# A change to a kernel

A Trainium2 kernel in Tile for eight cores. Each change is traced through the code before it is run; then its result is given, and at the end why.

## The inputs

From the reference program:

~~~python
D_MODEL = 1024
BATCH = 1
SEQ = 512
DEPTH = 2
HEAD_DIM = 64
SWA_HEADS = 6
SWA_KV_HEADS = 2
SWA_GROUP = SWA_HEADS // SWA_KV_HEADS
SWA_WINDOW = 128
DIL_WINDOWS = (128, 512, 2048)
DIL_RATES = (1, 4, 16)
DIL_GROUPS = 3
DIL_HEADS_PER_GROUP = 2
DIL_HEADS = DIL_GROUPS * DIL_HEADS_PER_GROUP
MEM_HEADS = 4
MEM_LEN = 256
N_BUCKETS = 32
MAX_DISTANCE = 2048
SELF_HEADS = SWA_HEADS + DIL_HEADS
FFN_DIM = 2816
BLOCK = 128
N_BRANCH = 3
N_SANDWICH = 6
EPS = 1e-6
A_Q = SWA_HEADS * HEAD_DIM
A_KV = SWA_KV_HEADS * HEAD_DIM
B_W = DIL_HEADS * HEAD_DIM
C_W = MEM_HEADS * HEAD_DIM
P_IN = A_Q + 2 * A_KV + 3 * B_W + C_W
kernel_name = "hybrid_swa_dilated_memory_macaron_block"
_drawn_inputs = setup_float32
def setup_float32(seed: int = 0) -> dict:
    key = jax.random.key(0)
    ks = jax.random.split(key, 20)
    f32 = jnp.float32
    def nrm(k, shape, fan_in):
        return jax.random.normal(k, shape, f32) * (fan_in ** -0.5)
    return {
        "x": jax.random.normal(ks[0], (BATCH, SEQ, D_MODEL), f32),
        "mem": jax.random.normal(ks[1], (BATCH, MEM_LEN, D_MODEL), f32),
        "rel_bias": 0.5 * jax.random.normal(ks[2], (N_BUCKETS, SELF_HEADS), f32),
        "norm_gain": 1.0 + 0.05 * jax.random.normal(ks[3], (DEPTH, N_SANDWICH, D_MODEL), f32),
        "mem_norm_gain": 1.0 + 0.05 * jax.random.normal(ks[4], (DEPTH, D_MODEL), f32),
        "w_ffn1_in": nrm(ks[5], (DEPTH, D_MODEL, 2 * FFN_DIM), D_MODEL),
        "w_ffn1_out": nrm(ks[6], (DEPTH, FFN_DIM, D_MODEL), FFN_DIM),
        "w_in": nrm(ks[7], (DEPTH, D_MODEL, P_IN), D_MODEL),
        "sinks": 0.5 * jax.random.normal(ks[8], (DEPTH, SWA_HEADS), f32),
        "w_mem_kv": nrm(ks[9], (DEPTH, D_MODEL, 2 * C_W), D_MODEL),
        "w_gate": nrm(ks[10], (DEPTH, D_MODEL, N_BRANCH * D_MODEL), D_MODEL),
        "b_gate": 0.01 * jax.random.normal(ks[11], (DEPTH, N_BRANCH, D_MODEL), f32),
        "w_br_a": nrm(ks[12], (DEPTH, A_Q, D_MODEL), A_Q),
        "w_br_b": nrm(ks[13], (DEPTH, B_W, D_MODEL), B_W),
        "w_br_c": nrm(ks[14], (DEPTH, C_W, D_MODEL), C_W),
        "w_o": nrm(ks[15], (DEPTH, D_MODEL, D_MODEL), D_MODEL),
        "w_ffn2_in": nrm(ks[16], (DEPTH, D_MODEL, 2 * FFN_DIM), D_MODEL),
        "w_ffn2_out": nrm(ks[17], (DEPTH, FFN_DIM, D_MODEL), FFN_DIM),
    }
def setup_float32(seed=0):
    import zlib
    import numpy as np
    out = dict(_drawn_inputs(seed))
    spreads = {}
    factors = {'sinks': 5.46, 'b_gate': 8.0}
    for name, (base, spread) in spreads.items():
        noise = np.random.default_rng([zlib.crc32(name.encode()), seed]).standard_normal(out[name].shape)
        drawn = base * np.exp(spread * noise) if base else spread * noise
        out[name] = __import__('jax').numpy.asarray(drawn.astype(out[name].dtype))
    for name, factor in factors.items():
        out[name] = (out[name] * factor).astype(out[name].dtype)
    return out
def setup_inputs():
    return {k: jnp.asarray(v).astype(jnp.bfloat16) for k, v in setup_float32(0).items()}
~~~

## The kernel

This version passes the check below. Parts that the changes do not touch are left out, as marked.

~~~python
import numpy as np
from contextlib import ExitStack
from concourse import mybir, bass
BF = mybir.dt.bfloat16
F32 = mybir.dt.float32
ALU = mybir.AluOpType
ACT = mybir.ActivationFunctionType
AX = mybir.AxisListType
EPS = 1e-6
NEG = -1e30
RG = [list(range(8))]
H = 352
MT = [(0, 128), (128, 128), (256, 96)]
DEPTH = 2
TOP, LEN = 511, 1024
def input_shard_spec():
    A = ("core_a", "core_b", "hbm")
    return {
        "w_ffn1_out": (None, A, None),
        "w_ffn2_out": (None, A, None),
        "w_gate": (None, None, A),
# ... lines 22 to 27 stand in the diff
    large = max_exact + (np.log(d / np.float32(max_exact)) / np.float32(np.log(2048 / max_exact))
                         * np.float32(16)).astype(np.int32)
    large = np.minimum(large, 31)
    return np.where(dist < max_exact, dist, large)
def _onehot(valid):
    oh = np.zeros((33, LEN), np.float32)
    for u in range(LEN):
# ... lines 35 to 40 left out
def _consts():
# ... lines 42 to 48 left out
    ], axis=1).astype(bf)
    idx = np.arange(128)
    ident = np.eye(128, dtype=np.float32)
    flip = np.zeros((128, 128), np.float32)
# ... lines 53 to 56 left out
    return oh, np.concatenate([ident, flip, perm], axis=1).astype(bf), pair
def kernel(tc, ins, outs):
    nc = tc.nc
    out = outs[0]
    oh_np, id_np, pair_np = _consts()
    oh_d = nc.inline_tensor(oh_np, name="c_onehot")
    id_d = nc.inline_tensor(id_np, name="c_ident")
# ... lines 64 to 69 stand in the diff
        wp = es.enter_context(tc.sbuf_pool(name="wts", bufs=1))
        fw = es.enter_context(tc.sbuf_pool(name="ffnw", bufs=2))
        xp = es.enter_context(tc.sbuf_pool(name="xchg", bufs=1))
        wk = es.enter_context(tc.sbuf_pool(name="work", bufs=1))
        pp = es.enter_context(tc.psum_pool(name="mm", bufs=3))
        pt = es.enter_context(tc.psum_pool(name="tp", bufs=1))
        def mmt(h, shape=(128, 512), dt=F32):
            return pp.tile(list(shape), dt, name=f"mm{h}", tag=f"mm{h}")
        def tpt(h, shape, dt=BF):
            return pt.tile(list(shape), dt, name=f"tp{h}", tag=f"tp{h}")
        def wt(h, name, shape, dt, bufs=1):
            return wk.tile(list(shape), dt, name=f"{name}{h}", tag=f"{name}{h}", bufs=bufs)
        x, xbs = [], []
        for h in range(2):
            xb = wt(h, "xb", (128, 256), BF)
            src = ins["x"][0, bass.ds(pid * 32 + 256 * h, 32), :].rearrange("t (f c) -> (t f) c", f=4)
# ... lines 86 to 89 left out
        ident, flip, perm = idf[:, 0:128], idf[:, 128:256], idf[:, 256:384]
# ... lines 91 to 99 left out
        def pace(inst, n=1):
            for _ in range(n):
                if pending:
                    d = pending.pop(0)()
                    tc.add_manual_dep(d.ins, inst.ins.name, DEP, reason="pace weight loads")
        def queue_load(o, i):
            pending.append(lambda: nc.sync.dma_start(out=o, in_=i))
        def load_ffn(l, which):
            win, wout = ins[f"w_ffn{which}_in"], ins[f"w_ffn{which}_out"]
            wi = fw.tile([128, 8, 2, H], BF, name="wi", tag="wi")
            src = win[l].rearrange("(k p) (two n) -> p k two n", p=128, two=2)
            for k in range(8):
                queue_load(wi[:, k], src[:, k, :, bass.ds(pid * H, H)])
            wo = fw.tile([128, 3, 1024], BF, name="wo", tag="wo")
            for m, (o, n) in enumerate(MT):
# ... lines 115 to 130 stand in the diff
                queue_load(br[64 * hh:64 * hh + 64, 0:3, :],
                           ins["w_br_a"][l, 192 * hh:192 * hh + 192, :].rearrange("(i d) n -> d i n", d=64))
            b = ins["w_br_b"][l].rearrange("(k p) n -> p k n", p=128)
            for k in range(3):
                queue_load(br[:, 3 + k, :], b[:, k])
            b = ins["w_br_c"][l].rearrange("(k p) n -> p k n", p=128)
            for k in range(2):
                queue_load(br[:, 6 + k, :], b[:, k])
            o = wp.tile([128, 8, 1024], BF, name="w_o", tag="w_o")
            src = ins["w_o"][l].rearrange("(k p) n -> p k n", p=128)
            for k in range(8):
                queue_load(o[:, k], src[:, k])
            return br, o
        ffn_w = load_ffn(0, 1)
# ... lines 145 to 148 left out
        ones128 = cp.tile([128, 128], BF, name="ones128")
# ... lines 150 to 152 left out
        Qbs = []
# ... lines 154 to 167 left out
        def rstd_of(src, eps, h):
            junk = wt(h, "junk", (128, 256), BF)
            ss = wt(h, "ss", (128, 1), F32)
            nc.scalar.activation(junk[:], src, ACT.Square, accum_out=ss[:])
            p = tpt(h, (128, 1), F32)
            nc.tensor.matmul(p[:], lhsT=pairm[:], rhs=ss[:], start=True, stop=True)
            v = wt(h, "var", (128, 1), F32)
            nc.vector.tensor_scalar_add(v[:], p[:], eps)
# ... lines 176 to 183 stand in the diff
            for j in range(2):
                nc.tensor.transpose(tp[:, j, :], xn[:, 128 * j:128 * j + 128], ident)
            hT = wt(h, "hT", (128, 8, 32), BF)
            c0 = (l * 6 + i) * 8
            nc.vector.tensor_tensor(
                out=hT[:].rearrange("p (f j) t -> p j f t", f=4),
                in0=tp[:].rearrange("p j (f t) -> p j f t", f=4),
# ... lines 191 to 203 stand in the diff
                inc = 0
                for (dst, src, kind, pat) in pairs:
                    inc += cc.remote_dma_broadcast_einops(dst, src, remote_sem=s, sizes={"j": 8} if "(j p)" in pat else None, **{kind: pat})
                cc.wait_inc(s, inc, acquire=[p[0] for p in pairs])
        def gather_h(hT, h):
# ... lines 209 to 219 stand in the diff
                    last = nc.tensor.matmul(dst[0:n], lhsT=wi[:, k, two, o:o + n], rhs=hg[:, :, k, :],
                                            start=(k == 0), stop=(k == 7), skip_group_check=True)
                pace(last)
            def glu(pa, pb, n, m0, nm):
                t = wt(h, "glu", (128, 512), F32)
                w = 256 * nm
                nc.scalar.activation(t[0:n, 0:w], pa[0:n, 0:w], ACT.Tanh, scale=0.5)
                nc.vector.scalar_tensor_tensor(out=t[0:n, 0:w], in0=t[0:n, 0:w], scalar=1.0, in1=pa[0:n, 0:w],
                                               op0=ALU.add, op1=ALU.mult)
                nc.vector.tensor_tensor(out=hid[0:n, m0:m0 + nm, :].rearrange("p m t -> p (m t)"), in0=t[0:n, 0:w],
                                        in1=pb[0:n, 0:w], op=ALU.mult)
            pa, pb = mmt(h), mmt(h)
# ... lines 232 to 245 stand in the diff
                    o, n = MT[m]
                    for s in range(2):
                        c = 32 * (2 * s2 + s)
                        for f in range(4):
                            last = nc.tensor.matmul(po[32 * f:32 * f + 32, s, :], lhsT=hid[0:n, m, c:c + 32],
                                                    rhs=wo[0:n, m, 256 * f:256 * f + 256], start=(m == 0 and s == 0), stop=(m == 2),
                                                    tile_position=(0, 32 * f), skip_group_check=True)
                return last
            def done(po, s2):
                if s2 % 2:
                    nc.vector.tensor_copy(part[:, 2 * s2:2 * s2 + 2, :], po[:])
                else:
                    nc.scalar.copy(part[:, 2 * s2:2 * s2 + 2, :], po[:])
# ... lines 259 to 285 stand in the diff
                vs = wt(ty % 2, "glu", (6, LEN), BF)
                for c in range(0, LEN, 512):
                    pv = mmt(1)
                    nc.tensor.matmul(pv[0:n, :], lhsT=relb[:, h0:h1], rhs=scr[0:33, ty * LEN + c:ty * LEN + c + 512],
                                     start=True, stop=True)
                    nc.vector.tensor_copy(vs[0:n, c:c + 512], pv[0:n, :])
                nc.sync.dma_start(out=vec_d[h0:h1, :], in_=vs[0:n, :])
            for h in range(2):
                nk = 256 * (h + 1)
                b = cp.tile([128, 3, nk], BF, name=f"bias{h}")
                for i in range(3):
                    for part_, (h0, hs) in enumerate(((i, 3), (6 + 2 * i, 1))):
                        for a in range(2):
                            base = vec_d[h0 + hs * a, bass.ds(TOP - 31 - 256 * h - pid * 32, nk)]
# ... lines 300 to 316 stand in the diff
            for mt in range(2):
                mb = scr[:, 3072 + 1024 * mt:4096 + 1024 * mt]
                mn = scr[:, 5120 + 1024 * mt:6144 + 1024 * mt]
                nc.sync.dma_start(out=mb, in_=ins["mem"][0, 128 * mt:128 * mt + 128, :])
                ss = wt(mt, "mss", (128, 1), F32)
                nc.scalar.activation(mn, mb, ACT.Square, accum_out=ss[:])
                r = wt(mt, "mr", (128, 1), F32)
                nc.vector.tensor_scalar(out=r[:], in0=ss[:], scalar1=1.0 / 1024, scalar2=EPS, op0=ALU.mult, op1=ALU.add)
# ... lines 325 to 340 left out
            for l in range(2):
                vc = cp.tile([128, 2, 256], BF, name=f"vc{l}")
# ... lines 343 to 348 left out
        gB = cp.tile([128, 2, 3, 256], BF, name="gB")
# ... lines 350 to 352 left out
        def prep_small():
            ng = ins["norm_gain"]
            for l in range(2):
                for f in range(4):
                    v = ng[l, :, 256 * f:256 * f + 256].rearrange("(i two) c -> two i c", two=2)[1]
                    nc.scalar.dma_start(out=gB[32 * f:32 * f + 32, l, :, :], in_=v.partition_broadcast(32))
            for l in range(2):
                nc.sync.dma_start(out=brow[3 * l:3 * l + 3, :],
                                  in_=ins["b_gate"][l].rearrange("i (k p) -> (i k) p", p=128)[bass.ds(pid * 3, 3), :])
            snk = cp.tile([64, 6], BF, name="snk")
            for l in range(2):
                for hh in range(2):
# ... lines 365 to 411 stand in the diff
                gp = mmt(h, (128, 256))
# ... lines 413 to 446 stand in the diff
                        last = nc.tensor.matmul(od[64 * hh:64 * hh + 64, 32 * pr:32 * pr + 32], lhsT=v_of(t)[:, 64 * hh:64 * hh + 64],
                                                rhs=PT[:, t, c0 + 32 * hh:c0 + 32 * hh + 32], start=(t == 0), stop=(t == nt - 1),
                                                tile_position=(0, 64 * hh), skip_group_check=True)
                return last
            def dens(dcol, cols):
                for hh in range(2):
                    for n_, c in enumerate(cols[hh]):
                        last = nc.tensor.matmul(od[64 * hh:64 * hh + 64, 256 + 32 * dcol:288 + 32 * dcol], lhsT=ones[:], rhs=c,
# ... lines 455 to 485 stand in the diff
            nc.vector.tensor_reduce(mj[64:128, :], negm[64:128, 0:3], axis=AX.X, op=ALU.min)
# ... lines 487 to 492 stand in the diff
            nc.scalar.activation(ek[0:64, :], ek[0:64, :], ACT.Exp)
            Ds = wt(h, "Ds", (128, 3, 64), BF)
            for i in range(3):
# ... lines 496 to 529 stand in the diff
            acc = wt(h, "glu", (128, 2, 256), F32)
            for b, (k0, k1) in enumerate(((0, 3), (3, 6), (6, 8))):
                bp = mmt(h, (128, 256))
                for t in range(8):
# ... lines 534 to 610 stand in the diff
            exchange([(xg[:], xo[:], "repeat", "R p c -> S p R c")], h)
            o = out[0, 256 * h:256 * h + 256, :].rearrange("(r t) c -> t r c", r=8)
# ... lines 613 to 615 stand in the diff
~~~

## The check

Each version is built for the chip and then run in the instruction-level simulator with its race detector on. The run must end, and the outputs must be finite and agree with the reference within bounds. A version can fail by a data race, a semaphore race, a deadlock, NaN or inf, wrong values, a read of memory that it has not written, or a refusal by the build. The simulator fills memory that was never written with NaN and refuses most reads of bytes that still belong to an earlier tile. Tile gives a tile its slot at its first write; tiles of one tag take their slots in the order in which the code first writes them, while other ready work may be reordered; a deadlock over slots is found when the kernel is built. The race detector takes semaphore waits and drains, with what follows from them, as order. Queue order serves between TensorE's matmuls and transposes, except in the row-tile case below; on another engine it does not order a compute instruction's write after an earlier compute instruction's read, whatever the distance. It also counts as data races, when nothing orders them, two engines on one PSUM bank and 32-partition quadrant, reads included; two matmuls from different row tiles of one tiling mode into one bank and quadrant; and two Pool instructions in which different Q7 cores both read or both write the same 16 partitions, the cores being counted from each operand's start partition. A wait on an engine's compute instruction covers its earlier compute instructions. Most reads of SBUF or PSUM bytes last written under another tensor's name are refused, padding included.

## Change 1, to the kernel above

~~~diff
--- before.py
+++ after.py
@@ -22,6 +22,11 @@
         "w_mem_kv": ("core_a", None, ("core_b", "hbm")),
         "mem_norm_gain": ("core_a", None),
     }
+def _take(g, n):
+    for _ in range(n):
+        if next(g, 1) is not None:
+            return
+        yield
 def _bucket(dist):
     max_exact = 16
     d = np.maximum(dist, 1).astype(np.float32)
@@ -64,6 +69,13 @@
     pr_d = nc.inline_tensor(pair_np, name="c_pair")
     vec_d = nc.dram_tensor("bias_vecs", [12, LEN], BF)
     pid = nc.sync.partition_id()
+    g3, g6 = (pid >= 3), (pid >= 6)
+    o_q1 = 128 * pid - 64 * ((pid >= 1) + (pid >= 2)) + 384 * g3 + 768 * g6
+    o_q2 = o_q1 + 192 - 128 * g3
+    o_kv = 128 * pid + 384 + 512 * (pid >= 1) - 896 * (pid >= 4) + 768 * (pid >= 5)
+    o_q1 = o_q1.with_bounds(min_val=0, max_val=1920)
+    o_q2 = o_q2.with_bounds(min_val=64, max_val=1984)
+    o_kv = o_kv.with_bounds(min_val=384, max_val=1664)
     DEP = mybir.DependencyInfo(mybir.DependencyClass.Sync, mybir.DependencyReason.DATA)
     with ExitStack() as es:
         cp = es.enter_context(tc.sbuf_pool(name="const", bufs=1))
@@ -115,16 +127,19 @@
                 queue_load(wo[0:n, m, :], wout[l, o:o + n, :])
             return wi, wo
         def load_in(l):
-            t = wp.tile([128, 8, 2048], BF, name="w_in", tag="w_in")
             src = ins["w_in"][l].rearrange("(k p) n -> p k n", p=128)
-            for k in range(8):
-                queue_load(t[:, k, 0:1024], src[:, k, 0:1024])
-                queue_load(t[:, k, 1024:2048], src[:, k, 1024:2048])
+            tq = wp.tile([128, 8, 2, 64], BF, name="w_q", tag="w_q", bufs=2)
+            tk = wp.tile([128, 8, 128], BF, name="w_kv", tag="w_kv", bufs=2)
+            for k in range(0, 8, 4):
+                queue_load(tk[:, k:k + 4], src[:, k:k + 4, bass.ds(o_kv, 128)])
+            for k in range(0, 8, 4):
+                for a, o in enumerate((o_q1, o_q2)):
+                    queue_load(tq[:, k:k + 4, a], src[:, k:k + 4, bass.ds(o, 64)])
             g = wp.tile([128, 8, 384], BF, name="w_g", tag="w_g", bufs=2)
             src = ins["w_gate"][l].rearrange("(k p) n -> p k n", p=128)
             for k in range(0, 8, 2):
                 queue_load(g[:, k:k + 2], src[:, k:k + 2])
-            return t, g
+            return tk, tq, g
         def load_out(l):
             br = wp.tile([128, 8, 1024], BF, name="w_br", tag="w_br")
             for hh in range(2):
@@ -176,8 +191,7 @@
             r = wt(h, "rstd", (128, 1), F32)
             nc.gpsimd.tensor_tensor(out=r[:], in0=v[:], in1=mhalf[:], op=ALU.pow)
             return r
-        def prenorm_T(l, i, h):
-            r = rstd_of(x[h][:], EPS, h)
+        def pre_T(r, l, i, h):
             xn = wt(h, "xn", (128, 256), BF)
             nc.vector.tensor_scalar_mul(xn[:], x[h][:], r[:])
             tp = tpt(h, (128, 2, 128))
@@ -191,13 +205,6 @@
                 in1=gT[:, c0:c0 + 8].rearrange("p (f j) -> p j f", f=4).unsqueeze(3).to_broadcast([128, 2, 4, 32]),
                 op=ALU.mult)
             return hT
-        def postnorm_add(y, l, ii, half, yscale, h):
-            r = rstd_of(y, EPS * yscale * yscale, h)
-            t = wt(h, "pn", (128, 256), F32)
-            nc.vector.scalar_tensor_tensor(out=t[:], in0=y, scalar=r[:], in1=gB[:, l, ii, :],
-                                           op0=ALU.mult, op1=ALU.mult)
-            nc.vector.scalar_tensor_tensor(out=x[h][:], in0=t[:], scalar=0.5 if half else 1.0, in1=x[h][:],
-                                           op0=ALU.mult, op1=ALU.add)
         def exchange(pairs, stream):
             with tc.collective(replica_groups=RG, shared_outs=[p[0] for p in pairs], sems=1, stream=stream) as cc:
                 (s,) = cc.sems
@@ -209,11 +216,10 @@
             hg = xp.tile([128, 8, 8, 32], BF, name=f"hg{h}", tag=f"hg{h}")
             exchange([(hg[:], hT[:], "repeat", "R p k t -> S p R k t")], h)
             return hg
-        def ffn_pre(l, which, h):
-            return gather_h(prenorm_T(l, 0 if which == 1 else 4, h), h)
-        def ffn_in(hg, wts, h):
+        def ffn_in(hg, wts, h, res):
             wi, wo = wts
             hid = wt(h, "hid", (128, 3, 256), BF)
+            res["hid"] = hid
             def proj(dst, two, m):
                 o, n = MT[m]
                 for k in range(8):
@@ -232,14 +238,18 @@
             for two, p in ((0, pa), (1, pb)):
                 for m in range(2):
                     proj(p[:, 256 * m:256 * m + 256], two, m)
-            glu(pa, pb, 128, 0, 2)
+                    if (two, m) == (1, 1):
+                        glu(pa, pb, 128, 0, 2)
+                    yield
             pa2, pb2 = mmt(h, (128, 256)), mmt(h, (128, 256))
             proj(pa2, 0, 2)
+            yield
             proj(pb2, 1, 2)
             glu(pa2, pb2, 96, 2, 1)
-            return hid
-        def ffn_out(hid, wts, h):
+            yield
+        def ffn_out(res, wts, h):
             wi, wo = wts
+            hid = res["hid"]
             part = xp.tile([128, 8, 256], BF, name=f"part{h}", tag=f"part{h}")
             def mms(po, s2, ms):
                 for m in ms:
@@ -259,27 +269,49 @@
             pos = [mmt(h, (128, 2, 256)) for _ in range(2)]
             for s2 in range(2):
                 mms(pos[s2], s2, (0, 1))
+                yield
             for s2 in range(2):
                 pace(mms(pos[s2], s2, (2,)))
                 done(pos[s2], s2)
+            yield
             for s2 in (2, 3):
                 po = mmt(h, (128, 2, 256))
                 pace(mms(po, s2, (0, 1, 2)))
                 done(po, s2)
+                if s2 == 2:
+                    yield
             recv = xp.tile([128, 8, 256], BF, name=f"recv{h}", tag=f"recv{h}")
             exchange([(recv[:], part[:], "rearrange", "R p S c -> S p R c")], h)
-            return recv
-        def ffn_post(recv, l, which, h):
+            res["recv"] = recv
+            yield
+        def norms(y, l, ii, half, yscale, nxt, h, res):
+            r = rstd_of(y, EPS * yscale * yscale, h)
+            yield
+            t = wt(h, "pn", (128, 256), F32)
+            nc.vector.scalar_tensor_tensor(out=t[:], in0=y, scalar=r[:], in1=gB[:, l, ii, :],
+                                           op0=ALU.mult, op1=ALU.mult)
+            nc.vector.scalar_tensor_tensor(out=x[h][:], in0=t[:], scalar=0.5 if half else 1.0, in1=x[h][:],
+                                           op0=ALU.mult, op1=ALU.add)
+            if nxt is None:
+                return
+            ln, i = nxt
+            r = rstd_of(x[h][:], EPS, h)
+            yield
+            res["hg"] = gather_h(pre_T(r, ln, i, h), h)
+            yield
+        def ffn_post(res, l, which, h, nxt):
+            recv = res["recv"]
             y = mmt(h, (128, 256))
             for r in range(8):
                 nc.tensor.matmul(y[:], lhsT=ident, rhs=recv[:, r, :], start=(r == 0), stop=(r == 7))
-            postnorm_add(y[:], l, 0 if which == 1 else 2, True, 2.0, h)
+            yield
+            yield from norms(y[:], l, 0 if which == 1 else 2, True, 2.0, nxt, h, res)
         bias = []
         def prep_bias():
             relb = cp.tile([33, 12], BF, name="relb")
             nc.vector.memset(relb[32:33, :], NEG)
             nc.sync.dma_start(out=relb[0:32, :], in_=ins["rel_bias"][:, :])
-            scr = wp.tile([128, 8192], BF, name="scr", tag="w_br")
+            scr = wp.tile([33, 4 * LEN], BF, name="scr")
             nc.sync.dma_start(out=scr[0:33, 0:4 * LEN], in_=oh_d[:, :])
             for ty, (h0, h1) in enumerate(((0, 6), (6, 8), (8, 10), (10, 12))):
                 n = h1 - h0
@@ -300,17 +332,11 @@
                             src = bass.AP(base.tensor, base.offset, [[1, 32], [1, nk]])
                             o0 = 64 * part_ + 32 * a
                             nc.sync.dma_start(out=b[o0:o0 + 32, i, :], in_=src)
-                bp = cp.tile([128, 3, nk], BF, name=f"biasp{h}")
-                for i in range(3):
-                    for a in range(h + 1):
-                        nc.gpsimd.tensor_copy(
-                            out=bp[:, i, 256 * a:256 * a + 256].rearrange("p (b r t) -> p b r t", b=2, r=8),
-                            in_=b[:, i, 256 * a:256 * a + 256].rearrange("p (r b t) -> p b r t", r=8, b=2))
-                bias.append((b, bp))
+                bias.append(b)
         memkv = cp.tile([128, 8, 256], BF, name="memkv")
         vcs = []
         def prep_mem():
-            scr = wp.tile([128, 8192], BF, name="scr2", tag="w_o")
+            scr = wp.tile([128, 7168], BF, name="scr2")
             memT = scr[:, 0:2048].rearrange("p (k m) -> p k m", k=8)
             mkv = scr[:, 2048:3072].rearrange("p (k n) -> p k n", k=8)
             nc.sync.dma_start(out=mkv, in_=ins["w_mem_kv"][0].rearrange("(k p) n -> p k n", p=128))
@@ -365,47 +391,34 @@
                     nc.sync.dma_start(out=snk[32 * hh:32 * hh + 32, 3 * l:3 * l + 3],
                                       in_=ins["sinks"][l, 3 * hh:3 * hh + 3].partition_broadcast(32))
             nc.vector.tensor_scalar_mul(nsink[:], snk[:], -1.0)
+        def prep_bT():
             bps = tpt(1, (128, 6))
             nc.tensor.transpose(bps[:], brow[:], ident[0:6, 0:6])
             nc.vector.tensor_scalar_mul(bT[:], bps[:], 0.5)
-        st = [dict(), dict()]
-        def mix_pre(l, h):
-            st[h]["hT"] = prenorm_T(l, 2, h)
-            st[h]["hg"] = gather_h(st[h]["hT"], h)
-        def mix_kv(l, h, w_in, n_pace):
-            s = st[h]
-            hT = s["hT"]
-            kvp = mmt(h, (128, 256))
-            for t, c in enumerate((384, 1024, 1152, 1280)):
-                for k in range(8):
-                    last = nc.tensor.matmul(kvp[:, 32 * t:32 * t + 32], lhsT=w_in[:, k, c:c + 128], rhs=hT[:, k, :],
-                                            start=(k == 0), stop=(k == 7), skip_group_check=True)
+        KV = xp.tile([128, 2, 8, 256], BF, name="KV")
+        Vt = xp.tile([128, 2, 2, 4, 128], BF, name="Vt")
+        def mix_kvq(s, h, w_kv, w_q):
+            hg = s["hg"]
+            kvp, qp = mmt(h, (128, 256)), mmt(h, (128, 256))
             for k in range(8):
-                for v, c in enumerate((512, 1408, 1536, 1664)):
-                    last = nc.tensor.matmul(kvp[32 * v:32 * v + 32, 128:256], lhsT=hT[:, k, :], rhs=w_in[:, k, c:c + 128],
-                                            start=(k == 0), stop=(k == 7), tile_position=(0, 32 * v), skip_group_check=True)
-            pace(last, n_pace)
+                last = nc.tensor.matmul(kvp[:], lhsT=w_kv[:, k, :], rhs=hg[:, :, k, :], start=(k == 0), stop=(k == 7))
+            pace(last)
             ks = wt(h, "ks", (128, 256), BF)
-            nc.vector.tensor_copy(ks[:], kvp[:])
-            exchange([(s["K"], ks[:, 0:128], "repeat", "R p c -> S p R c"),
-                      (s["V"], ks[:, 128:256], "repeat", "R (j p) c -> S (R p) j c")], h)
-            qp = mmt(h, (128, 8, 32))
-            for i in range(3):
-                for k in range(8):
-                    for hh in range(2):
-                        c = 192 * hh + 64 * i
-                        nc.tensor.matmul(qp[64 * hh:64 * hh + 64, i, :], lhsT=w_in[:, k, c:c + 64], rhs=hT[:, k, :],
-                                         start=(k == 0), stop=(k == 7), tile_position=(0, 64 * hh), skip_group_check=True)
-            for t, c in enumerate((640, 768, 896, 1792, 1920)):
-                for k in range(8):
-                    last = nc.tensor.matmul(qp[:, 3 + t, :], lhsT=w_in[:, k, c:c + 128], rhs=hT[:, k, :],
-                                            start=(k == 0), stop=(k == 7), skip_group_check=True)
-                if t % 2:
-                    pace(last, n_pace)
+            nc.scalar.copy(ks[:], kvp[:])
+            yield
+            for k in range(8):
+                last = nc.tensor.matmul(qp[:], lhsT=w_q[:, k].rearrange("p a c -> p (a c)"), rhs=hg[:, :, k, :],
+                                        start=(k == 0), stop=(k == 7))
+            pace(last)
+            qs = wt(h, "qs", (128, 8, 32), BF)
+            nc.vector.tensor_scalar_mul(qs[:].rearrange("p s t -> p (s t)"), qp[:], 0.125)
+            qr = xp.tile([128, 8, 32], BF, name=f"qr{h}", tag=f"qr{h}")
+            exchange([(KV[:, h], ks[:], "repeat", "R p c -> S p R c"),
+                      (qr[:], qs[:], "rearrange", "R p S t -> S p R t")], h)
             for hh in range(2):
-                nc.scalar.mul(out=Qbs[h][64 * hh:64 * hh + 64, :, hh, :], in_=qp[64 * hh:64 * hh + 64], mul=0.125)
-        def mix_gates(l, h, w_g, n_pace):
-            s = st[h]
+                nc.vector.tensor_copy(Qbs[h][64 * hh:64 * hh + 64, :, hh, :], qr[64 * hh:64 * hh + 64])
+            yield
+        def mix_gates(s, l, h, w_g):
             hg = s["hg"]
             gs = wt(h, "gs", (128, 8, 3, 32), BF)
             for j in range(3):
@@ -413,34 +426,34 @@
                 for k in range(8):
                     last = nc.tensor.matmul(gp[:], lhsT=w_g[:, k, 128 * j:128 * j + 128], rhs=hg[:, :, k, :],
                                             start=(k == 0), stop=(k == 7))
-                pace(last, n_pace)
+                pace(last)
                 t = wt(h, "glu", (128, 256), F32)
                 nc.scalar.activation(t[:], gp[:], ACT.Tanh, scale=0.5, bias=bT[:, 3 * l + j:3 * l + j + 1])
                 nc.vector.tensor_scalar(out=gs[:, :, j, :], in0=t[:].rearrange("p (r t) -> p r t", r=8), scalar1=0.5, scalar2=0.5,
                                         op0=ALU.mult, op1=ALU.add)
+                if j < 2:
+                    yield
             gr = xp.tile([128, 8, 96], BF, name=f"gr{h}", tag=f"gr{h}")
             exchange([(gr[:], gs[:].rearrange("p s j t -> p s (j t)"), "rearrange", "R p S c -> S p R c")], h)
             s["gr"] = gr
-        def attention(l, h, n_pace):
-            s = st[h]
+            yield
+        def attention(s, l, h):
             Qb = Qbs[h]
             nh = h + 1
             nk = 256 * nh
             q64 = [Qb[:, pr].rearrange("p a t -> p (a t)") for pr in range(8)]
-            Kg, Vg, Kp = st[0]["Kall"], st[0]["Vall"], st[0]["Kp"]
-            for kt in range(4):
-                nc.vector.tensor_copy(out=Kp[:, h, kt].rearrange("p b (r t) -> p b r t", r=8),
-                                      in_=Kg[:, h, :, kt, :].rearrange("p r (b t) -> p b r t", b=2))
             vc = vcs[l]
             negm = wt(h, "negm", (128, 4), BF)
-            sm = mmt(h, (128, 256))
-            for p_ in range(2):
-                nc.tensor.matmul(sm[64 * p_:64 * p_ + 64, :], lhsT=q64[6 + p_], rhs=memkv[:, 4 * l + p_, :],
-                                 start=True, stop=True, tile_position=(0, 64 * p_), skip_group_check=True)
-            nc.vector.tensor_reduce(negm[:, 3:4], sm[:], axis=AX.X, op=ALU.max, negate=True)
             D = wt(h, "D", (128, 4, 128), BF)
-            nc.vector.tensor_scalar_mul(D[:, 3, :], ident, negm[:, 3:4])
-            od = mmt(h)
+            PAIRS = [((i, 0), (3 + i, 1 + i)) for i in range(3)]
+            def scores(i):
+                sp = mmt(h, (128, nk))
+                nc.tensor.matmul(sp[:], lhsT=flip, rhs=bias[h][:, i, :], start=True, stop=False, skip_group_check=True)
+                for p_, (qi, kt) in enumerate(PAIRS[i]):
+                    last = nc.tensor.matmul(sp[64 * p_:64 * p_ + 64, :], lhsT=q64[qi], rhs=KV[:, 0:nh, kt, :],
+                                            start=False, stop=True, tile_position=(0, 64 * p_), skip_group_check=True)
+                nc.vector.tensor_reduce(negm[:, i:i + 1], sp[:], axis=AX.X, op=ALU.max, negate=True)
+                return last
             def pv(pr, v_of, PT, c0, nt):
                 for hh in range(2):
                     for t in range(nt):
@@ -455,31 +468,13 @@
                                                 start=(n_ == 0), stop=(n_ == len(cols[hh]) - 1),
                                                 tile_position=(0, 64 * hh), skip_group_check=True)
                 return last
-            stm = mmt(h, (128, 2, 128))
-            for t in range(2):
-                nc.tensor.matmul(stm[:, t, :], lhsT=ones128[:], rhs=D[:, 3, :], start=True, stop=False, skip_group_check=True)
-                for p_ in range(2):
-                    nc.tensor.matmul(stm[:, t, 64 * p_:64 * p_ + 64], lhsT=memkv[:, 4 * l + p_, 128 * t:128 * t + 128],
-                                     rhs=q64[6 + p_], start=False, stop=True, skip_group_check=True)
-            PTm = wt(h, "PTm", (128, 2, 128), BF)
-            nc.scalar.activation(PTm[:], stm[:], ACT.Exp)
+            for i in range(3):
+                pace(scores(i))
+                yield
+            sm = mmt(h, (128, 256))
             for p_ in range(2):
-                pv(6 + p_, lambda t: vc[:, t, 128 * p_:128 * p_ + 128], PTm, 64 * p_, 2)
-                dens(4 + p_, [[PTm[:, t, 64 * p_ + 32 * hh:64 * p_ + 32 * hh + 32] for t in range(2)] for hh in range(2)])
-            rd = wt(h, "rd", (128, 6, 32), F32)
-            oT = wt(h, "oT", (128, 8, 32), BF)
-            o3 = od[:, 0:256].rearrange("p (a t) -> p a t", a=8)
-            d3 = od[:, 256:448].rearrange("p (a t) -> p a t", a=6)
-            def rcp(a0, a1):
-                nc.vector.reciprocal(rd[:, a0:a1], d3[:, a0:a1])
-            for i in range(3):
-                sp = mmt(h, (128, nk))
-                nc.tensor.matmul(sp[:], lhsT=flip, rhs=bias[h][0][:, i, :], start=True, stop=False, skip_group_check=True)
-                for p_, (qi, kt) in enumerate(((i, 0), (3 + i, 1 + i))):
-                    nc.tensor.matmul(sp[64 * p_:64 * p_ + 64, :], lhsT=q64[qi],
-                                     rhs=Kg[:, 0:nh, :, kt, :].rearrange("p h r t -> p (h r) t"),
-                                     start=False, stop=True, tile_position=(0, 64 * p_), skip_group_check=True)
-                nc.vector.tensor_reduce(negm[:, i:i + 1], sp[:], axis=AX.X, op=ALU.max, negate=True)
+                nc.tensor.matmul(sm[64 * p_:64 * p_ + 64, :], lhsT=q64[6 + p_], rhs=memkv[:, 4 * l + p_, :],
+                                 start=True, stop=True, tile_position=(0, 64 * p_), skip_group_check=True)
             nm = wt(h, "nm", (128, 3), BF)
             nc.vector.tensor_tensor(out=nm[0:64, :], in0=negm[0:64, 0:3], in1=nsink[:, 3 * l:3 * l + 3], op=ALU.min)
             mj = wt(h, "mj", (128, 1), BF)
@@ -487,6 +482,14 @@
             nc.vector.tensor_copy(nm[64:128, :], mj[64:128, :].to_broadcast([64, 3]))
             for i in range(3):
                 nc.vector.tensor_scalar_mul(D[:, i, :], ident, nm[:, i:i + 1])
+            nc.vector.tensor_reduce(negm[:, 3:4], sm[:], axis=AX.X, op=ALU.max, negate=True)
+            nc.vector.tensor_scalar_mul(D[:, 3, :], ident, negm[:, 3:4])
+            vps = tpt(h, (128, 8, 128))
+            for t2 in range(2):
+                for v in range(4):
+                    nc.tensor.transpose(vps[:, 4 * t2 + v, :], KV[:, h, 4 + v, 128 * t2:128 * t2 + 128], ident)
+            nc.scalar.copy(Vt[:, h].rearrange("p a v c -> p (a v c)"), vps[:].rearrange("p v c -> p (v c)"))
+            yield
             ek = wt(h, "ek", (128, 3), F32)
             nc.gpsimd.memset(ek[64:128, :], 0.0)
             nc.vector.tensor_tensor(out=ek[0:64, :], in0=nm[0:64, :], in1=nsink[:, 3 * l:3 * l + 3], op=ALU.subtract)
@@ -496,34 +499,66 @@
                 nc.vector.tensor_scalar_mul(Ds[:, i, :], ident[:, 0:64], ek[:, i:i + 1])
             nt = 2 * nh
             PTs = []
-            for i in range(3):
+            def transposed(i):
                 sT = mmt(h, (128, nt, 128))
-                bv = bias[h][1][:, i, :].rearrange("p (t k) -> p t k", k=128)
                 for t in range(nt):
-                    hk, t2 = t // 2, t % 2
-                    nc.tensor.matmul(sT[:, t, :], lhsT=bv[:, t, :], rhs=flip, start=True, stop=False, skip_group_check=True)
-                    nc.tensor.matmul(sT[:, t, :], lhsT=ones128[:], rhs=D[:, i, :], start=False, stop=False, skip_group_check=True)
-                    for p_, (qi, kt) in enumerate(((i, 0), (3 + i, 1 + i))):
-                        last = nc.tensor.matmul(sT[:, t, 64 * p_:64 * p_ + 64], lhsT=Kp[:, hk, kt, t2, :],
-                                                rhs=q64[qi], start=False, stop=True, skip_group_check=True)
-                pace(last, n_pace)
+                    nc.tensor.matmul(sT[:, t, :], lhsT=bias[h][:, i, 128 * t:128 * t + 128], rhs=flip, start=True, stop=False,
+                                     skip_group_check=True)
+                    for p_, (qi, kt) in enumerate(PAIRS[i]):
+                        nc.tensor.matmul(sT[:, t, 64 * p_:64 * p_ + 64], lhsT=KV[:, t // 2, kt, 128 * (t % 2):128 * (t % 2) + 128],
+                                         rhs=q64[qi], start=False, stop=False, skip_group_check=True)
+                    last = nc.tensor.matmul(sT[:, t, :], lhsT=ones128[:], rhs=D[:, i, :], start=False, stop=True, skip_group_check=True)
+                pace(last)
                 PT = wt(h, "PT", (128, 4, 128), BF, bufs=3)
                 nc.scalar.activation(PT[:, 0:nt, :], sT[:], ACT.Exp)
                 PTs.append(PT)
-                pv(i, lambda t: Vg[:, t // 2, t % 2, :], PT, 0, nt)
-                pv(3 + i, lambda t: Vg[:, t // 2, 2 * (1 + i) + t % 2, :], PT, 64, nt)
+            def weighted(i):
+                PT = PTs[i]
+                pv(i, lambda t: Vt[:, t // 2, t % 2, 0, :], PT, 0, nt)
+                pv(3 + i, lambda t: Vt[:, t // 2, t % 2, 1 + i, :], PT, 64, nt)
                 last = dens(i, [[Ds[:, i, 32 * hh:32 * hh + 32]] + [PT[:, t, 32 * hh:32 * hh + 32] for t in range(nt)] for hh in range(2)])
-                pace(last, n_pace)
+                pace(last)
+            def rcp(a0, a1):
+                nc.vector.reciprocal(rd[:, a0:a1], d3[:, a0:a1])
+            rd = wt(h, "rd", (128, 6, 32), F32)
+            oT = wt(h, "oT", (128, 8, 32), BF)
+            transposed(0)
+            yield
+            transposed(1)
+            yield
+            od = mmt(h)
+            o3 = od[:, 0:256].rearrange("p (a t) -> p a t", a=8)
+            d3 = od[:, 256:448].rearrange("p (a t) -> p a t", a=6)
+            weighted(0)
+            yield
+            transposed(2)
+            yield
+            weighted(1)
+            yield
+            stm = mmt(h, (128, 2, 128))
+            for t in range(2):
+                nc.tensor.matmul(stm[:, t, :], lhsT=ones128[:], rhs=D[:, 3, :], start=True, stop=False, skip_group_check=True)
+                for p_ in range(2):
+                    nc.tensor.matmul(stm[:, t, 64 * p_:64 * p_ + 64], lhsT=memkv[:, 4 * l + p_, 128 * t:128 * t + 128],
+                                     rhs=q64[6 + p_], start=False, stop=True, skip_group_check=True)
+            PTm = wt(h, "PTm", (128, 2, 128), BF)
+            nc.scalar.activation(PTm[:], stm[:], ACT.Exp)
+            yield
+            weighted(2)
+            dens(3, [[P_[:, t, 64 + 32 * hh:96 + 32 * hh] for P_ in PTs for t in range(nt)] for hh in range(2)])
+            yield
+            for p_ in range(2):
+                pv(6 + p_, lambda t: vc[:, t, 128 * p_:128 * p_ + 128], PTm, 64 * p_, 2)
+                dens(4 + p_, [[PTm[:, t, 64 * p_ + 32 * hh:64 * p_ + 32 * hh + 32] for t in range(2)] for hh in range(2)])
+            rcp(0, 3)
+            rcp(3, 4)
             rcp(4, 6)
-            rcp(0, 3)
-            dens(3, [[P_[:, t, 64 + 32 * hh:96 + 32 * hh] for P_ in PTs for t in range(nt)] for hh in range(2)])
-            rcp(3, 4)
-            nc.vector.tensor_tensor(out=oT[:, 6:8], in0=o3[:, 6:8], in1=rd[:, 4:6], op=ALU.mult)
             nc.vector.tensor_tensor(out=oT[:, 0:3], in0=o3[:, 0:3], in1=rd[:, 0:3], op=ALU.mult)
             nc.vector.tensor_tensor(out=oT[:, 3:6], in0=o3[:, 3:6], in1=rd[:, 3:4].to_broadcast([128, 3, 32]), op=ALU.mult)
+            nc.vector.tensor_tensor(out=oT[:, 6:8], in0=o3[:, 6:8], in1=rd[:, 4:6], op=ALU.mult)
             s["oT"] = oT
-        def mix_merge(l, h, wts, n_pace):
-            s = st[h]
+            yield
+        def mix_merge(s, l, h, wts):
             br, wo = wts
             oT, gr = s["oT"], s["gr"]
             g = gr[:].rearrange("p r c -> p (r c)")
@@ -534,77 +569,39 @@
                     for k in range(k0, k1):
                         last = nc.tensor.matmul(bp[:, 32 * t:32 * t + 32], lhsT=br[:, k, 128 * t:128 * t + 128], rhs=oT[:, k, :],
                                                 start=(k == k0), stop=(k == k1 - 1), skip_group_check=True)
-                pace(last, n_pace)
+                pace(last)
                 nc.vector.tensor_tensor(out=acc[:, min(b, 1), :], in0=g[:, 256 * b:256 * b + 256], in1=bp[:], op=ALU.mult)
                 if b == 1:
                     nc.vector.tensor_tensor(out=acc[:, 0, :], in0=acc[:, 0, :], in1=acc[:, 1, :], op=ALU.add)
+                if b < 2:
+                    yield
             mg = wt(h, "mg", (128, 256), BF)
             nc.vector.tensor_tensor(out=mg[:], in0=acc[:, 0, :], in1=acc[:, 1, :], op=ALU.add)
+            yield
             y = mmt(h, (128, 256))
             for k in range(8):
                 for f in range(4):
                     last = nc.tensor.matmul(y[32 * f:32 * f + 32, :], lhsT=mg[:, 32 * k:32 * k + 32], rhs=wo[:, k, 256 * f:256 * f + 256],
                                             start=(k == 0), stop=(k == 7), tile_position=(0, 32 * f), skip_group_check=True)
-            pace(last, n_pace)
-            postnorm_add(y[:], l, 1, False, 1.0, h)
-        Kall = xp.tile([128, 2, 8, 4, 32], BF, name="Kall")
-        Vall = xp.tile([128, 2, 8, 128], BF, name="Vall")
-        for h in range(2):
-            st[h]["K"] = Kall[:, h].rearrange("p r k t -> p r (k t)")
-            st[h]["V"] = Vall[:, h]
-        Kp = xp.tile([128, 2, 4, 2, 128], BF, name="Kp")
-        st[0]["Kall"], st[0]["Vall"], st[0]["Kp"] = Kall, Vall, Kp
+            pace(last)
+            yield
+            yield from norms(y[:], l, 1, False, 1.0, (l, 4), h, s)
+        def step(g, n=1):
+            for _ in range(n):
+                if next(g, 1) is not None:
+                    return
+        def drain(*gs):
+            for g in gs:
+                for _ in g:
+                    pass
+        def weave(pattern, **gs):
+            for c in pattern:
+                next(gs[c], None)
+            drain(*gs.values())
         def flush(left=0):
             while len(pending) > left:
                 pending.pop(0)()
-        hgA = ffn_pre(0, 1, 0)
-        hgB = ffn_pre(0, 1, 1)
-        for l in range(DEPTH):
-            if l == 0:
-                w_in, w_g = load_in(0)
-            hidA = ffn_in(hgA, ffn_w, 0)
-            recvA = ffn_out(hidA, ffn_w, 0)
-            if l == 0:
-                prep_small()
-                prep_mem()
-                prep_bias()
-            hidB = ffn_in(hgB, ffn_w, 1)
-            ffn_post(recvA, l, 1, 0)
-            mix_pre(l, 0)
-            recvB = ffn_out(hidB, ffn_w, 1)
-            if l == 0:
-                flush()
-            w_out = load_out(l)
-            ffn_w2 = load_ffn(l, 2)
-            mix_kv(l, 0, w_in, 2)
-            mix_gates(l, 0, w_g, 1)
-            ffn_post(recvB, l, 1, 1)
-            mix_pre(l, 1)
-            mix_kv(l, 1, w_in, 2)
-            flush(11)
-            attention(l, 0, 1)
-            mix_merge(l, 0, w_out, 1)
-            hgA = ffn_pre(l, 2, 0)
-            mix_gates(l, 1, w_g, 1)
-            attention(l, 1, 1)
-            mix_merge(l, 1, w_out, 1)
-            flush()
-            hgB = ffn_pre(l, 2, 1)
-            if l + 1 < DEPTH:
-                nxt = load_ffn(l + 1, 1)
-                w_in, w_g = load_in(l + 1)
-            hidA = ffn_in(hgA, ffn_w2, 0)
-            recvA = ffn_out(hidA, ffn_w2, 0)
-            hidB = ffn_in(hgB, ffn_w2, 1)
-            ffn_post(recvA, l, 2, 0)
-            if l + 1 < DEPTH:
-                hgA = ffn_pre(l + 1, 1, 0)
-            recvB = ffn_out(hidB, ffn_w2, 1)
-            ffn_post(recvB, l, 2, 1)
-            if l + 1 < DEPTH:
-                ffn_w = nxt
-                hgB = ffn_pre(l + 1, 1, 1)
-        for h in range(2):
+        def store(h):
             xo = wt(h, "xn", (128, 256), BF)
             nc.vector.tensor_copy(xo[:], x[h][:])
             xg = xp.tile([128, 8, 256], BF, name=f"recv{h}", tag=f"recv{h}")
@@ -613,3 +610,64 @@
             for f in range(4):
                 eng = nc.scalar if f % 2 else nc.sync
                 eng.dma_start(out=o[:, :, 256 * f:256 * f + 256], in_=xg[32 * f:32 * f + 32])
+        A, B = dict(), dict()
+        st = (A, B)
+        es.enter_context(tc.manual_schedule(engines={mybir.EngineType.PE}))
+        for h in range(2):
+            r = rstd_of(x[h][:], EPS, h)
+            st[h]["hg"] = gather_h(pre_T(r, 0, 0, h), h)
+        w_kv, w_q, w_g = load_in(0)
+        w_out = load_out(0)
+        prep_small()
+        postB = iter(())
+        for l in range(DEPTH):
+            weave("aabababbaa", a=ffn_in(A["hg"], ffn_w, 0, A), b=postB)
+            drain(ffn_out(A, ffn_w, 0))
+            fB = ffn_in(B["hg"], ffn_w, 1, B)
+            step(fB, 5)
+            pA = ffn_post(A, l, 1, 0, (l, 2))
+            step(pA); step(fB); step(pA)
+            oB = ffn_out(B, ffn_w, 1)
+            step(oB, 3); step(pA); drain(oB); drain(pA)
+            if l == 0:
+                prep_bT()
+                prep_bias()
+                prep_mem()
+            flush()
+            ffn_w2 = load_ffn(l, 2)
+            pB = ffn_post(B, l, 1, 1, (l, 2))
+            weave("kkpgpgpgp", k=mix_kvq(A, 0, w_kv, w_q), p=pB, g=mix_gates(A, l, 0, w_g))
+            aA = attention(A, l, 0)
+            kB = mix_kvq(B, 1, w_kv, w_q)
+            weave("aaaaaaakak", a=aA, k=kB)
+            gB_ = mix_gates(B, l, 1, w_g)
+            mA = mix_merge(A, l, 0, w_out)
+            weave("gmgmgmm", g=gB_, m=_take(mA, 4))
+            aB = attention(B, l, 1)
+            weave("aaamaaamaaam", a=_take(aB, 9), m=mA)
+            flush()
+            if l + 1 < DEPTH:
+                nxt = load_ffn(l + 1, 1)
+                w_kv, w_q, w_g = load_in(l + 1)
+            fA = ffn_in(A["hg"], ffn_w2, 0, A)
+            step(fA)
+            drain(aB)
+            mB = mix_merge(B, l, 1, w_out)
+            weave("fmfmmfmfmfm", f=fA, m=_take(mB, 6))
+            oA = ffn_out(A, ffn_w2, 0)
+            weave("oom", o=oA, m=mB)
+            if l + 1 < DEPTH:
+                w_out = load_out(l + 1)
+            fB = ffn_in(B["hg"], ffn_w2, 1, B)
+            last_l = l + 1 == DEPTH
+            pA = ffn_post(A, l, 2, 0, None if last_l else (l + 1, 0))
+            step(fB, 5); step(pA); step(fB); step(pA)
+            oB = ffn_out(B, ffn_w2, 1)
+            step(oB, 3); step(pA); drain(oB); drain(pA)
+            postB = ffn_post(B, l, 2, 1, None if last_l else (l + 1, 0))
+            if last_l:
+                store(0)
+                drain(postB)
+                store(1)
+            else:
+                ffn_w = nxt
~~~

### Trace

1. Inventory, in diff order.
- `_take` is new: a generator limiter.
- `o_q1`, `o_q2`, `o_kv`, with the terms `g3`, `g6`, are per-core column offsets on the sync engine.
- `load_in` drops `w_in` (32 KiB) and adds `w_q` and `w_kv`, 2 KiB each with bufs=2.
- `prenorm_T` becomes `pre_T`; `postnorm_add` becomes the generator `norms`.
- `ffn_in`, `ffn_out` and `ffn_post` become generators that pass tiles through `res`.
- `scr` and `scr2` leave tags `w_br` and `w_o`; `biasp` goes; `prep_bT` is split off.
- `KV`, `Vt`, `qs` and `qr` replace `Kall`, `Vall` and `Kp`; K, V and Q columns are now computed per core and exchanged.
- `attention` is reordered, with V transposed into tag `tp{h}`.
- The main loop is woven, with `manual_schedule` on PE.

2. Do the offsets pick the right columns?
- `o_kv`: pid 0 gives 384; pid 1 gives 128+384+512=1024; pid 3 gives 1280; pid 4 gives 512+384+512-896=512; pid 5 gives 640+384+512-896+768=1408; pid 7 gives 1664. These are the removed lists (384, 1024, 1152, 1280) and (512, 1408, 1536, 1664), so K is 0..3 and V is 4..7.
- `o_q1`: 0, 64, 128, 640, 768, 896, 1792, 1920. `o_q2`: 192, 256, 320, then `o_q1`+64. These equal the removed `192 * hh + 64 * i` and the five 128-wide blocks.
- The largest reach is 1984+64=2048, inside `P_IN`, and every value lies inside its `with_bounds`. The loads go through `nc.sync`, which owns `pid`.

3. Does the Q route keep slots and tokens? `qp` rows are the two 64-column halves from `p a c -> p (a c)`, and its columns are (rank, t) from `hg[:, :, k, :]`. The pattern `"R p S t -> S p R t"` puts rank R's block for tokens of S at `qr[:, R]`, so slot R is Q block R. The copy into `Qbs[h][64*hh:..., :, hh, :]` keeps the former half layout, and the 0.125 is applied once, in `qs`. The `gr` exchange uses the same form of pattern. Both destinations stand in `acquire`.

4. Is token order consistent now that `biasp` is gone? Rank r, token t, half h is sequence position 256h+32r+t, so `KV[:, h, kt, :]` is in natural order. `bias` is read in natural order too, and `bias[h][:, i, 128*t:128*t+128]` meets `KV[:, t // 2, kt, 128*(t % 2):...]` at the same keys. `vps[:, 4*t2+v]` transposes `KV[:, h, 4+v, 128*t2:...]`; the flattened copy gives `Vt[:, h, t2, v]`, read as `Vt[:, t // 2, t % 2, 0 or 1+i]`. All three agree. The former permutation served only the old V layout.

5. PSUM sizes and flags. `vps` takes 8×128×2=2048 bytes, one bank. Tags `mm0` and `mm1` take three banks each, `tp0` and `tp1` one each: eight. The Trainium skill's PSUM page says a start clears bits over the whole bank on the quadrants written. In `transposed`, each t runs start, scores, then `ones128` before the next t starts. `pv` and `dens` finish a group before the next, and no yield splits one. In `mms`, s=1 at m=0 has no start and finds bits cleared by s=0. The 2-byte transposes have unit step and even runs, so each element lands at its own address. Moving D after the scores changes only the fp32 summing order; masked entries stay near -1e30, finite.

6. Can fixed PE order starve a slot? Every weave joins one h=0 generator to one h=1 generator, but for "kkpgpgpgp", which has two of h=0, one after the other.
- `mm1` in `aB`: sp, sp, sp, sm, sT0, sT1, od, sT2, stm. `od` stays live, leaving two slots; sT0 and sT1 are freed by ACT Exp, issued in code before the later writes.
- `ffn_in` makes four tiles over three slots; `glu(pa, pb, 128, 0, 2)` precedes the yield before `pa2`.
- `PT` has three slots for three live tiles. `glu{h}`, `rstd{h}` and `hT{h}` have one user per half at a time: `mA` (h=0) beside `aB` (h=1), `mB` beside `fA`.
- In "kkpgpgpgp", `k` and `g` both use `mm0`, one after the other, and `p` uses `mm1`.
No cycle appears.

7. Is each weight load issued before its reader? `load_in` now queues 2+4+4=10, `load_out` 2+3+2+8=15, `load_ffn` 8+3=11. The first `wi` must come from lines 145 to 148, which are left out; nothing near them is edited.
- Layer 0: the 25 queued are paced, then `flush()` runs before `mix_kvq`. `load_ffn(l, 2)`'s 11 are finished by the `flush()` before `step(fA)`.
- Then 11+10 are queued. `fA` paces 6, `weighted(2)` 1, `mB` 4, `oA` 4: 15. `load_out(1)` adds 15, giving 21 left; `fB` 6 and `oB` 4 leave 11. All 21 earlier loads, including `wi` and `wo` of layer 1, are out before the next `ffn_in`. The 11 left belong to `load_out(1)` and go at the next `flush()`, before `mA`.
- `w_br` and `w_o` have one slot; `load_out(l + 1)` comes after `weave("oom", ...)` drained `mB`, the last reader.

8. Are generator results set before use? `ffn_out` reads `res["hid"]` at its first `next`; `step(fB, 5)` and one more step reach the sixth yield, after `glu(pa2, pb2, 96, 2, 1)`. `recv` is set before `pA` is first stepped. Apart from the first `gather_h` calls before the loop, `A["hg"]` comes from a drained `pA` or `mA`; `B["hg"]` comes from `pB`, `mB` and, in layer 1, `postB`, each drained before its reader is called. `_take(aB, 9)` stops after `weighted(1)`, and `drain(aB)` finishes before `mB` reads `oT` and `gr`.

9. Reuse of exchanged buffers. `KV[:, 0]` and `Vt[:, 0]` are read by `aB`; they are rewritten only in the next layer's `kA`/`aA`, after `drain(aB)`. `KV[:, 1]` arrives during `aA`, which reads only half 0. `hg{h}` is gathered again only after all its matmul readers in code. `shared_outs` names each destination, so the collective carries the cross-core readiness; Tile tracks the local side.

10. Preparation and space. `prep_bT` runs before `mix_gates`; `prep_small` and thus `gB` precede the first `norms`; `prep_bias` and `prep_mem` precede `attention`. Visible slices of `scr2` end at 6144+1024=7168, its exact width; lines 325 to 340 are left out. Growth is about 8+14+8+12+2 KiB against removals of 32+4.5+12 KiB, so the total falls slightly.

11. Weighing. No fault is met in the printed lines. The riskiest access is layer 1's `wi`, issued only through pacing with no flush before `ffn_in`; the count of 25 paces against 21 loads closes it. The remaining doubt is in unseen lines and in how the builder takes comparisons as offset terms. The forecast is a pass.

Verdict before the run: it passes the check (chance of passing: 82 in 100).

### Result

The version passed the check.

## Why change 1 passed

A near version deadlocked:

~~~text
concourse.bass_interp.DeadlockException: Deadlock detected!
Tile ek0_2691 (needed by I-2692, InstMemset from kernel.py::493) is waiting for a slot of tag 'ek0' (without tag= or offset=, a tile's tag is its name) of pool 'work' (bufs=1); all of that tag's slots are held by ek0_949.
Tile ek1_3051 (needed by I-3052, InstMemset from kernel.py::493) is waiting for a slot of tag 'ek1' (without tag= or offset=, a tile's tag is its name) of pool 'work' (bufs=1); all of that tag's slots are held by ek1_1309.
Tile scr_650 (needed by I-651, InstDMACopy from kernel.py::315) is waiting for a slot of tag 'w_br' of pool 'wts' (bufs=1); all of that tag's slots are held by w_br_222.
[cut]
~~~

From that version to this one:

~~~diff
--- before.py
+++ after.py
@@ -312,5 +312,5 @@
             nc.vector.memset(relb[32:33, :], NEG)
             nc.sync.dma_start(out=relb[0:32, :], in_=ins["rel_bias"][:, :])
-            scr = wp.tile([128, 8192], BF, name="scr", tag="w_br")
+            scr = wp.tile([33, 4 * LEN], BF, name="scr")
             nc.sync.dma_start(out=scr[0:33, 0:4 * LEN], in_=oh_d[:, :])
             for ty, (h0, h1) in enumerate(((0, 6), (6, 8), (8, 10), (10, 12))):
@@ -337,5 +337,5 @@
         vcs = []
         def prep_mem():
-            scr = wp.tile([128, 8192], BF, name="scr2", tag="w_o")
+            scr = wp.tile([128, 7168], BF, name="scr2")
             memT = scr[:, 0:2048].rearrange("p (k m) -> p k m", k=8)
             mkv = scr[:, 2048:3072].rearrange("p (k n) -> p k n", k=8)
@@ -392,4 +392,5 @@
                                       in_=ins["sinks"][l, 3 * hh:3 * hh + 3].partition_broadcast(32))
             nc.vector.tensor_scalar_mul(nsink[:], snk[:], -1.0)
+        def prep_bT():
             bps = tpt(1, (128, 6))
             nc.tensor.transpose(bps[:], brow[:], ident[0:6, 0:6])
@@ -618,4 +619,5 @@
         w_kv, w_q, w_g = load_in(0)
         w_out = load_out(0)
+        prep_small()
         postB = iter(())
         for l in range(DEPTH):
@@ -629,5 +631,5 @@
             step(oB, 3); step(pA); drain(oB); drain(pA)
             if l == 0:
-                prep_small()
+                prep_bT()
                 prep_bias()
                 prep_mem()
~~~

The easiest place to break is the scratch of `prep_bias`. `load_out(0)` now runs before the loop, so its `w_br` loads are released by `pace` in the first FFN, before `prep_bias`. The tag has one slot.

In the near version `scr` also used `tag="w_br"`. The message names that wait directly: `scr_650` needs the slot held by `w_br_222`. That tile is freed only after `mix_merge` has read it. `mix_merge` needs `oT`, `attention` needs `bias`, and `bias` comes from `vec_d`, which is computed from `scr`. The cycle closes. The `ek0` and `ek1` waits are likely downstream, the second layer's tiles waiting for an attention that cannot run.

Here `scr` has no tag, so its name gives it its own slot. `scr2` is likewise off `w_o`, which the same early load would likely have blocked; the message is cut there. The rule comes from the message and the stated Tile behaviour: a slot goes to the tile first written, and the next write waits for release.

The near version likely had a second fault, not run: it called `prep_small()` after `drain(pA)`, although `norms` inside `pA` reads `gB`. Here `prep_small()` precedes the loop.

On a chip. No chip run of this version is shown, and a pass in the simulator leaves that open.

The trace in hindsight. The forecast was right. Step 10 comes nearest: it orders `gB` before the first `norms` and sizes the new scratch. Step 1 lists the deciding edit, that `scr` and `scr2` leave tags `w_br` and `w_o`, but no step says that the earlier `load_out(0)` makes it necessary; step 7 noted the single slot only against `mB`.

Step 7 has two false counts. "the 25 queued are paced": layer 0 offers 6+4+6+4=20 paces before `flush()`, so at least 5 are left to it. "The 11 left ... go at the next `flush()`": the next layer's `ffn_in` paces 6, `ffn_out` 4, and the first step of `fB` 1, so all 11 are gone before it.

Steps 7 and 10 leaned on left-out lines for the first `wi` and the rest of `prep_mem`; the pass settles both in the simulator, and the offset comparisons too.

To carry over. When a weight load moves earlier, check every scratch tile that borrows the same single-slot tag: if the weight is written first and its last reader depends on that scratch, the build deadlocks.
